# Start phase of the first layer: matmul order within a weight chunk, earlier high-part splits, a PE warm-up burst, and the order of PSUM evacuations against modulation steps

A Trainium2 kernel in Tile, reviewed for correctness before it was run.

## The reference

~~~python
import math
import jax, jax.numpy as jnp
from jax import lax
import numpy as np
D_MODEL = 2048
BATCH = 1
SEQ = 512
DEPTH = 2
D_MIX = D_MODEL
HEAD_DIM = 128
N_HEADS_A = 8
N_HEADS_B = 8
D_A = N_HEADS_A * HEAD_DIM
D_B = N_HEADS_B * HEAD_DIM
IDX_HEADS = 16
IDX_DIM = 64
TOPK_MAX = 256
Q_BLOCK = 128
RET_CHUNK = 128
N_BUCKETS = 32
MAX_EXACT = 16
MAX_DISTANCE = 128
ROPE_BASE = 10000.0
EPS = 1e-6
IN_SIZES = (D_A, HEAD_DIM, HEAD_DIM, D_A, IDX_HEADS * IDX_DIM, IDX_DIM, IDX_HEADS, D_B, D_B, D_B, D_B)
N_IN = 2 * D_A + 2 * HEAD_DIM + IDX_HEADS * IDX_DIM + IDX_DIM + IDX_HEADS + 4 * D_B
kernel_name = "hymba_dsa_retnet_hybrid"
def rmsnorm(x, g):
    xf = x.astype(jnp.float32)
    y = xf * lax.rsqrt(jnp.mean(xf * xf, axis=-1, keepdims=True) + EPS)
    return (y * g.astype(jnp.float32)).astype(x.dtype)
def head_groupnorm(x, g):
    xf = x.astype(jnp.float32)
    mu = jnp.mean(xf, axis=-1, keepdims=True)
    var = jnp.mean(jnp.square(xf - mu), axis=-1, keepdims=True)
    y = (xf - mu) * lax.rsqrt(var + EPS)
    B, S, H, D = x.shape
    return (y.reshape(B, S, H * D) * g.astype(jnp.float32)).astype(x.dtype)
def rotary(x, pos):
    half = x.shape[-1] // 2
    inv = ROPE_BASE ** (-jnp.arange(half, dtype=jnp.float32) / half)
    ang = pos.astype(jnp.float32)[..., None] * inv
    cos = jnp.cos(ang)[:, :, None, :]
    sin = jnp.sin(ang)[:, :, None, :]
    xf = x.astype(jnp.float32)
    x1, x2 = xf[..., :half], xf[..., half:]
    return jnp.concatenate([x1 * cos - x2 * sin, x1 * sin + x2 * cos], axis=-1).astype(x.dtype)
def t5_bucket(rel):
    rel = jnp.maximum(rel, 0)
    relf = jnp.maximum(rel, 1).astype(jnp.float32)
    large = MAX_EXACT + (jnp.log(relf / MAX_EXACT) / math.log(MAX_DISTANCE / MAX_EXACT)
                         * (N_BUCKETS - MAX_EXACT)).astype(jnp.int32)
    large = jnp.minimum(large, N_BUCKETS - 1)
    return jnp.where(rel < MAX_EXACT, rel, large)
def sparse_attention(q, k, v, q_idx, k_idx, w_idx, pos, rel_bias):
    B, S, H, Dh = q.shape
    n_blk = S // Q_BLOCK
    top_k = min(TOPK_MAX, S // 4)
    scale = HEAD_DIM ** -0.5
    key_pos = jnp.arange(S)
    def block(xs):
        qb, qib, wb, pb, start = xs
        t = start + jnp.arange(Q_BLOCK)
        dots = jnp.einsum('bqhd,bsd->bqhs', qib, k_idx).astype(jnp.float32)
        I = jnp.einsum('bqh,bqhs->bqs', wb.astype(jnp.float32), jax.nn.relu(dots))
        causal = key_pos[None, :] <= t[:, None]
        I = jnp.where(causal[None], I, -jnp.inf)
        _, sel = lax.top_k(I, top_k)
        valid = sel <= t[None, :, None]
        ks = jax.vmap(lambda kb, ib: kb[ib])(k, sel)
        vs = jax.vmap(lambda vb, ib: vb[ib])(v, sel)
        ps = jax.vmap(lambda pb_, ib: pb_[ib])(pos, sel)
        bias = rel_bias[t5_bucket(pb[:, :, None] - ps)]
        bias = jnp.moveaxis(bias, -1, 2).astype(jnp.float32)
        logits = jnp.einsum('bqhd,bqkd->bqhk', qb, ks).astype(jnp.float32) * scale + bias
        logits = jnp.where(valid[:, :, None, :], logits, -jnp.inf)
        p = jax.nn.softmax(logits, axis=-1).astype(v.dtype)
        return jnp.einsum('bqhk,bqkd->bqhd', p, vs)
    def to_blocks(a):
        return a.reshape((B, n_blk, Q_BLOCK) + a.shape[2:]).swapaxes(0, 1)
    xs = (to_blocks(q), to_blocks(q_idx), to_blocks(w_idx), to_blocks(pos),
          jnp.arange(n_blk) * Q_BLOCK)
    out = lax.map(block, xs)
    return out.swapaxes(0, 1).reshape(B, S, H, Dh)
def retention(q, k, v):
    B, S, H, D = q.shape
    C = RET_CHUNK
    nC = S // C
    log_g = jnp.log1p(-jnp.exp2(-5.0 - jnp.arange(H, dtype=jnp.float32)))
    i = jnp.arange(C, dtype=jnp.float32)
    diff = i[:, None] - i[None, :]
    dmask = jnp.where(diff >= 0, jnp.exp(log_g[:, None, None] * jnp.maximum(diff, 0.0)), 0.0)
    qc = q.astype(jnp.float32).reshape(B, nC, C, H, D)
    kc = k.astype(jnp.float32).reshape(B, nC, C, H, D)
    vc = v.astype(jnp.float32).reshape(B, nC, C, H, D)
    s_in = jnp.einsum('bnihd,bnjhd->bnhij', qc, kc) * dmask
    intra = jnp.einsum('bnhij,bnjhd->bnihd', s_in, vc)
    zeta = jnp.exp(log_g[None, :] * (C - 1.0 - i)[:, None])
    u = jnp.einsum('bnjhd,bnjhe->bnhde', kc * zeta[None, None, :, :, None], vc)
    g_chunk = jnp.exp(log_g * C)[None, :, None, None]
    def step(R, u_n):
        return g_chunk * R + u_n, R
    _, R_prev = lax.scan(step, jnp.zeros((B, H, D, D), jnp.float32), u.swapaxes(0, 1))
    R_prev = R_prev.swapaxes(0, 1)
    xi = jnp.exp(log_g[None, :] * (i + 1.0)[:, None])
    cross = jnp.einsum('bnihd,bnhde->bnihe', qc, R_prev) * xi[None, None, :, :, None]
    return (intra + cross).reshape(B, S, H, D)
def setup_inputs(seed: int = 0) -> dict:
    key = jax.random.key(seed)
    ks = jax.random.split(key, 12)
    f32 = jnp.float32
    x = jax.random.normal(ks[0], (BATCH, SEQ, D_MODEL), f32)
    c = jax.random.normal(ks[1], (BATCH, D_MODEL), f32)
    positions = jnp.broadcast_to(jnp.arange(SEQ, dtype=jnp.int32)[None, :], (BATCH, SEQ))
    rel_bias = 0.5 * jax.random.normal(ks[2], (N_BUCKETS, N_HEADS_A), f32)
    norm_gain = 1.0 + 0.05 * jax.random.normal(ks[3], (DEPTH, D_MODEL), f32)
    w_mod = 0.5 * D_MODEL ** -0.5 * jax.random.normal(ks[4], (DEPTH, D_MODEL, 3 * D_MODEL), f32)
    b_mod = 0.02 * jax.random.normal(ks[5], (DEPTH, 3 * D_MODEL), f32)
    w_in = D_MODEL ** -0.5 * jax.random.normal(ks[6], (DEPTH, D_MODEL, N_IN), f32)
    q_norm_gain = 1.0 + 0.05 * jax.random.normal(ks[7], (DEPTH, HEAD_DIM), f32)
    k_norm_gain = 1.0 + 0.05 * jax.random.normal(ks[8], (DEPTH, HEAD_DIM), f32)
    ret_norm_gain = 1.0 + 0.05 * jax.random.normal(ks[9], (DEPTH, D_B), f32)
    w_out = D_MIX ** -0.5 * jax.random.normal(ks[10], (DEPTH, D_MIX, D_MODEL), f32)
    return {"x": x, "c": c, "positions": positions, "rel_bias": rel_bias,
            "norm_gain": norm_gain, "w_mod": w_mod, "b_mod": b_mod, "w_in": w_in,
            "q_norm_gain": q_norm_gain, "k_norm_gain": k_norm_gain,
            "ret_norm_gain": ret_norm_gain, "w_out": w_out}
def reference(x, c, positions, rel_bias, norm_gain, w_mod, b_mod, w_in,
              q_norm_gain, k_norm_gain, ret_norm_gain, w_out):
    B, S, _ = x.shape
    split_points = [int(p) for p in np.cumsum(IN_SIZES)[:-1]]
    c_act = jax.nn.silu(c)
    for l in range(DEPTH):
        mod = c_act @ w_mod[l] + b_mod[l]
        shift, scale, gate = jnp.split(mod, 3, axis=-1)
        h = rmsnorm(x, norm_gain[l]) * (1.0 + scale[:, None, :]) + shift[:, None, :]
        proj = h @ w_in[l]
        q_a, k_a, v_a, g_a, q_i, k_i, w_i, q_b, k_b, v_b, g_b = jnp.split(proj, split_points, axis=-1)
        q_a = rmsnorm(q_a.reshape(B, S, N_HEADS_A, HEAD_DIM), q_norm_gain[l])
        k_a = rmsnorm(k_a, k_norm_gain[l])
        att = sparse_attention(q_a, k_a, v_a, q_i.reshape(B, S, IDX_HEADS, IDX_DIM), k_i, w_i,
                               positions, rel_bias)
        y_a = att.reshape(B, S, D_A) * jax.nn.silu(g_a)
        q_b = rotary(q_b.reshape(B, S, N_HEADS_B, HEAD_DIM), positions)
        k_b = rotary(k_b.reshape(B, S, N_HEADS_B, HEAD_DIM), positions) * (HEAD_DIM ** -0.5)
        ret = retention(q_b, k_b, v_b.reshape(B, S, N_HEADS_B, HEAD_DIM))
        y_b = head_groupnorm(ret, ret_norm_gain[l]).astype(x.dtype) * jax.nn.silu(g_b)
        y = jnp.concatenate([y_a, y_b], axis=-1) @ w_out[l]
        x = x + gate[:, None, :] * y
    return x
_drawn_inputs = setup_inputs
def setup_inputs(seed=0):
    import zlib
    import numpy as np
    out = dict(_drawn_inputs(seed))
    spreads = {}
    factors = {'rel_bias': 3.762,
     'norm_gain': 2.748,
     'b_mod': 2.718,
     'q_norm_gain': 8.0,
     'k_norm_gain': 8.0,
     'ret_norm_gain': 5.435}
    for name, (base, spread) in spreads.items():
        noise = np.random.default_rng([zlib.crc32(name.encode()), seed]).standard_normal(out[name].shape)
        drawn = base * np.exp(spread * noise) if base else spread * noise
        out[name] = __import__('jax').numpy.asarray(drawn.astype(out[name].dtype))
    for name, factor in factors.items():
        out[name] = (out[name] * factor).astype(out[name].dtype)
    return out
~~~

## The kernel before

This version passed the check below.

Parts that the change does not touch are left out, as marked.

~~~python
import math
from collections import deque
from contextlib import ExitStack
import numpy as np
import concourse.bass as bass
import concourse.tile as tile
from concourse import mybir
from concourse._compat import with_exitstack
F32 = mybir.dt.float32
F32R = mybir.dt.float32r
BF = mybir.dt.bfloat16
I32 = mybir.dt.int32
AF = mybir.ActivationFunctionType
OP = mybir.AluOpType
PSUM = bass.MemoryType.PSUM
DRAM = bass.MemoryType.DRAM
AX = mybir.AxisListType
P = 128
T = 512
NB = T // P
D = 2048
KT = D // P
DEPTH = 2
HA = 8
HB = 8
N_IN = 7504
QA, KA, VA, GA, QI, KI, WI, QB, KB, VB, GB = (
    0, 1024, 1152, 1280, 2304, 3328, 3392, 3408, 4432, 5456, 6480)
EPS = 1e-6
NEG = -1e30
REPL = -3e38
TOPK = 128
TI = T - TOPK
GBUFS = 28
QC = 256
W12, W11, W22, S3, S1, S2, S4 = range(7)
SEVEN = [("P1", W11, "B11"), ("P6", S2, "T2"), ("P7", S3, "T3"), ("P5", S1, "T1"),
         ("P2", W12, "B21"), ("P4", W22, "T4"), ("P3", S4, "B22")]
BUD = 4.0
MWBUFS = 2
MODN = [{"QA": 0.5, "GA": 1.0, "GB": 1.5, "OUT": 1.65}, {"QK": 0.5, "GA": 1.0}]
DEBUG = False
PLAN = [("S", 0, 0), ("E", 0, 0, 2, 0), ("S", 0, 1), ("E", 0, 0, 2, 1), ("E", 1, 0, 2),
        ("E", 2, 0, 2), ("E", 3, 0, 2), ("E", 4, 0, 3), ("E", 5, 0, 3), ("S", 1), ("E", 6, 0, 4), ("E", 7, 0, 4),
        ("E", 0, 2, 6), ("E", 1, 2, 6), ("S", 2), ("E", 2, 2, 8), ("E", 3, 2, 8), ("S", 3),
        ("S", 4), ("E", 6, 4, 12), ("E", 7, 4, 12), ("S", 5), ("E", 4, 3, 12), ("E", 5, 3, 12), ("S", 6), ("S", 7)]
NE = 8
EARLY = [max(it[3] for it in PLAN if it[0] == "E" and it[1] == i) for i in range(NE)]
FREE = (2, 3, 4)
RMOD = 4.0
RBIAS, KBIAS = 6.0, 3
REST = [(0, 2, k) for k in range(16)] + [(1, q, k) for k in range(16) for q in (0, 1)] + [(1, 2, k) for k in range(16)]
HVA = 2
M0AHEAD = 4
MX0 = 2
WA, WS, WL = 24, 4, 8
C_ID, C_C, C_CAUS, C_INV, C_THR, C_BLK, C_ONE, C_END = 0, 128, 144, 272, 273, 274, 278, 406
C_BM, C_NG, C_RG, C_QG, C_KG, C_RB, C_RS, C_TOP, C_ALL = 406, 502, 534, 550, 552, 554, 562, 570, 571
def shape_constants():
    cst = np.zeros((P, C_END), np.float32)
    cst[:, C_ID:C_ID + P] = np.eye(P, dtype=np.float32)
    q = np.arange(P)
    cst[:, C_CAUS:C_CAUS + P] = np.where(q[None, :] <= q[:, None], 0.0, NEG)
    half = 64
    inv = np.power(10000.0, -np.arange(half, dtype=np.float64) / half).astype(np.float32)
    cst[:, C_INV] = np.concatenate([inv, inv])
    thr = [-3e38] + [float(r) for r in range(1, 17)]
    for k in range(1, 16):
        thr.append(float(math.ceil(16.0 * 2.0 ** (3.0 * k / 16.0) - 1e-9)))
    cst[:, C_THR] = -np.tile((np.array(thr, np.float64) - 0.5).astype(np.float32), 4)
    for t in range(4):
        cst[32 * t:32 * t + 32, C_BLK + t] = 1.0
    cst[:, C_ONE:C_ONE + P] = 1.0
    dec = np.zeros((HB, P, T), np.float32)
    f = np.arange(T)[None, :] - np.arange(P)[:, None]
    for h in range(HB):
        lg = math.log1p(-2.0 ** (-5.0 - h))
        dec[h] = np.where(f >= 0, np.exp(lg * np.maximum(f, 0)) * P ** -0.5, 0.0)
    dec = np.concatenate([dec, dec[:, :, :256], np.zeros((HB, P, P), np.float32), dec[:, :, :P]], axis=2)
    return cst, dec
def laid_out(host):
    cst, dec = shape_constants()
    prm = np.zeros((P, C_ALL - C_END), np.float32)
    def put(c0, rows):
        prm[:, c0 - C_END:c0 - C_END + rows.shape[0]] = rows.T
    cst[:, C_C:C_C + KT] = host["c"].reshape(KT, P).T
    put(C_BM, host["b_mod"].reshape(DEPTH * 3 * KT, P))
    put(C_NG, host["norm_gain"].reshape(DEPTH * KT, P))
    put(C_RG, host["ret_norm_gain"].reshape(DEPTH * HB, P))
    put(C_QG, host["q_norm_gain"])
    put(C_KG, host["k_norm_gain"])
    rel = host["rel_bias"]
    put(C_RB, np.tile(rel, (4, 1)).T)
    put(C_RS, np.tile(np.concatenate([np.zeros_like(rel[:1]), rel[:31]]), (4, 1)).T)
    put(C_TOP, np.tile(rel[31], 16)[None])
    seq = [(0, q, k) for k in range(KT) for q in (0, 1)] + REST
    mod = np.stack([host["w_mod"][l][:, q * D + P * k:q * D + P * (k + 1)].T for l, q, k in seq])
    return {"xt": np.ascontiguousarray(host["x"].reshape(T, D).T), "positions": host["positions"].reshape(T),
            "wmod": mod, "w_in": host["w_in"], "w_out": host["w_out"],
            "const": np.concatenate([cst, prm], axis=1), "decay": dec}
class Group:
    def __init__(self, W, cols, kper, kind, nt, act, evac, pool="pj", pre=None, post=None, name="", kr=(0, KT), t0=0):
        self.W, self.cols, self.kper, self.kind, self.nt = W, cols, kper, kind, nt
        self.act, self.evac, self.pool, self.pre, self.post, self.name = act, evac, pool, pre, post, name
        self.N = sum(w for _, w in cols)
        self.k0, self.k1 = kr
        self.t0 = t0
        self.nch = (self.k1 - self.k0) // kper
        self.ps = None
        self.by_ch = {}
@with_exitstack
def hybrid_trunk(ctx, tc, xt, positions, wmod, w_in, w_out, cst_d, dec_d, out):
    nc = tc.nc
    arena = ctx.enter_context(tc.tile_pool(name="arena", bufs=1))
    ring = ctx.enter_context(tc.tile_pool(name="ring", bufs=3))
    gen = ctx.enter_context(tc.tile_pool(name="gen", bufs=GBUFS))
    small = ctx.enter_context(tc.tile_pool(name="small", bufs=1))
    psum = ctx.enter_context(tc.tile_pool(name="psum", bufs=4, space=PSUM))
    dram = ctx.enter_context(tc.tile_pool(name="dram", bufs=1, space=DRAM))
# ... lines 120 to 127 left out
    def G(name, dt=F32):
        return gen.tile([P, T], dt, name=name, tag="g")
    def gen_mw(name, dt=F32):
        return gen.tile([P, D], dt, name=name, tag="mw", bufs=MWBUFS)
    def MW():
        return gen_mw("mw")
    def PX(name):
        return psum.tile([P, T], F32, name=name, tag="px")
    def A(i, name, dt=F32):
        return arena.tile([P, T], dt, name=name, tag=f"A{i}")
    def sm(name, n, tag=None, bufs=1, dt=F32):
        return small.tile([P, n], dt, name=name, tag=tag or name, bufs=bufs)
# ... lines 140 to 144 left out
    posi = gen.tile([P, T], I32, name="posi", tag="g")
# ... lines 146 to 155 left out
    xs_d = [xt.rearrange("(k p) t -> k p t", p=P), dram.tile([KT, P, T], F32, name="xs1")]
    bias_d = dram.tile([NB, P, HA, T], F32, name="bias_d")
# ... lines 158 to 164 left out
    MD = [sm(f"md{l}", 3 * KT) for l in range(DEPTH)]
    MB = [sm(f"mb{l}", 3 * KT) for l in range(DEPTH)]
# ... lines 167 to 178 left out
    def fill(budget):
        spent = 0.0
        for g in list(tasks):
            if spent >= budget:
                break
            while True:
                r = next(g, None)
                if r is None:
                    tasks.remove(g)
                    break
                cost, again = r
                spent += cost
                if not again or spent >= budget:
                    break
    def need(flag):
        n = 0
        while flag not in flags:
            n += 1
            assert n < 10000 and tasks, flag
# ... lines 198 to 210 left out
    def seven_hi(i):
        if "sum" not in seven:
            seven["sum"] = sm("wsum", D, tag="cb")
        w, s = wf[i], seven["sum"][:, i % 2 * 1024:(i % 2 + 1) * 1024]
        h = ring.tile([P, 1024], F32R, name="wh", tag="wh")
# ... lines 216 to 228 left out
    def seven_lo(i):
        h, s, pieces = whl[i]
        lo = ring.tile([P, 1024], F32R, name="wl", tag="wl")
# ... lines 232 to 234 left out
        def part(q):
            if q < 3:
                return h[:, q * QC:(q + 1) * QC], lo[:, q * QC:(q + 1) * QC]
            c0 = (q - 3) * QC
            sh, sl, c = next(p for p in pieces if p[2].start <= c0 < p[2].stop)
            o = c0 - c.start
            return sh[:, o:o + QC], sl[:, o:o + QC]
        whl[i] = h, lo, part
    def load_chunk(i):
        g, ch = stream[i]
        t = G("wf") if i in FREE else ring.tile([P, 1024], F32, name="wf", tag="wf")
        if g.kind == "7":
            seven_load(t, g, ch)
            wf[i] = t
            return
        v = t[:, :g.kper * g.N].rearrange("p (k n) -> p k n", n=g.N)
        o = 0
        for c0, w in g.cols:
            src = g.W[(g.k0 + ch * g.kper) * P:(g.k0 + (ch + 1) * g.kper) * P, c0:c0 + w]
            dma(v[:, :, o:o + w], src.rearrange("(k p) n -> p k n", p=P))
            o += w
        wf[i] = t
    def split_hi(i):
        g, ch = stream[i]
        if g.kind == "7":
            seven_hi(i)
            return
        n = g.kper * g.N
        h = G("wh", F32R) if i in FREE else ring.tile([P, 1024], F32R, name="wh", tag="wh")
        act(h[:, :n], wf[i][:, :n], AF.Copy)
        whl[i] = h
    def split_lo(i):
        g, ch = stream[i]
        if g.kind == "7":
            seven_lo(i)
            return
        n = g.kper * g.N
        lo = G("wl", F32R) if i in FREE else ring.tile([P, 1024], F32R, name="wl", tag="wl")
        tt(lo[:, :n], wf.pop(i)[:, :n], f(whl[i][:, :n]), op=OP.subtract)
        whl[i] = (whl[i], lo)
    def ahead(nd, ns, nh=0):
        while st["dma"] < min(nd, len(stream)):
            load_chunk(st["dma"])
            st["dma"] += 1
        while st["hi"] < min(max(ns, nh), len(stream)):
            split_hi(st["hi"])
            st["hi"] += 1
            if st["split"] < ns:
                split_lo(st["split"])
                st["split"] += 1
        while st["split"] < min(ns, len(stream)):
            split_lo(st["split"])
            st["split"] += 1
    def step(budget=3.0, modn=2):
        i = st["i"]
        st["i"] += 1
        g, ch = stream[i]
        first, last = ch == 0, ch == g.nch - 1
        ahead(i + 5, i + 3)
        if g.pre:
            g.pre(ch)
        st["mod"] += modn
        if whl:
            state["gate"] = f(whl[max(whl)][1][:, :1])
        while st["mod"] >= 1.0:
            st["mod"] -= 1.0
            next(modgen, None)
        if not last:
            fill(budget)
        g.by_ch.get(ch, chunk_mm)(i)
        if g.post:
            g.post(ch)
        if last:
            fill(budget)
            if DEBUG:
                print(i, g.name, [t.__name__ for t in tasks])
    def chunk_mm(i, only=None, late=None):
        g, ch = stream[i]
        if g.ps is None:
            g.ps = [psum.tile([P, T], F32, name=f"pj{n}", tag=g.pool) for n in range(g.nt)]
        end = only is None or only == g.kper - 1
        last = end and ch == g.nch - 1
        wh, wl = whl.pop(i) if end else whl[i]
        for n in range(g.nt):
            for kk in range(g.kper) if only is None else (only,):
                k = g.k0 + ch * g.kper + kk
                ah, al = g.act(k)
                s0, s1 = k == g.k0, k == g.k1 - 1
                if g.kind == "t":
                    o = kk * g.N + n * P
                    q, ah, al = g.ps[n][:, :T - g.t0], ah[:, g.t0:], al[:, g.t0:]
                    mm(q, wh[:, o:o + P], ah, start=s0, stop=False)
                    mm(q, wh[:, o:o + P], al, start=False, stop=False)
                    mm(q, wl[:, o:o + P], ah, start=False, stop=s1)
                else:
                    q = g.ps[n][:, :g.N]
                    o = kk * g.N
                    mm(q, ah[:, n * P:(n + 1) * P], wh[:, o:o + g.N], start=s0, stop=False)
                    mm(q, ah[:, n * P:(n + 1) * P], wl[:, o:o + g.N], start=False, stop=False)
                    mm(q, al[:, n * P:(n + 1) * P], wh[:, o:o + g.N], start=False, stop=s1)
            if last:
                if late is None:
                    g.evac(n, g.ps[n])
                else:
                    late.append((g.evac, n, g.ps[n]))
        if last:
            g.ps = None
    def mod_add(l, q, k, w, lo=0, hi=D):
        init = mpart["t"] if lo else 0.0
        a = mod_col(l, q, k)
        if hi < D:
            a = mpart["t"] = sm("mp", 1, bufs=4)
        if "gate" in state:
            nc.gpsimd.tensor_copy(a, state["gate"])
        nc.vector.tensor_tensor_reduce(w[:, lo:hi], w[:, lo:hi], cb[:, lo:hi], scale=ng(l, k, 1) if q == 1 else 1.0,
                                       scalar=init, op0=OP.mult, op1=OP.add, accum_out=a)
    def mod_end(l, a, n):
        tt(MD[l][:, a:a + n], MD[l][:, a:a + n], MB[l][:, a:a + n], op=OP.add)
    mpart = {}
    steps0 = [(b, lo, lo + D // 2) for b in range(4) for lo in (0, D // 2)] + [(b, 0, D) for b in range(4, 2 * KT)]
    m0 = {"load": 0, "add": 0, "mw": 0}
    m0_tile, m0_last = {}, {}
    def mod0_loads(lim=None):
        while m0["load"] < len(steps0):
            n = m0["load"]
            b, lo, hi = steps0[n]
            done = steps0[m0["add"]][0] if m0["add"] < len(steps0) else 2 * KT
            if lim is not None and n >= lim or b >= done + M0AHEAD:
                break
            if lo == 0:
                keys = [("mw", m0["mw"] % MWBUFS)] + [("HP", j) for j in range(b // 4 + 1, KT // 2)]
                free = [k for k in keys if k not in m0_last or m0_last[k] < done - (b < 2 * KT - 4)]
                if not free:
                    break
                k = min(free, key=lambda k: m0_last.get(k, -1))
                if k[0] == "mw":
                    m0["mw"] += 1
                    m0_tile[b] = MW()
                else:
                    m0_tile[b] = arena.tile([P, D], F32, name="mw0", tag=f"HP{k[1]}")
                m0_last[k] = b
            dma(m0_tile[b][:, lo:hi], wmod[b][:, lo:hi])
# ... lines 377 to 408 left out
    HP = {}
    def HLT(k, name):
        if k % 2 == 0:
            HP[k // 2] = arena.tile([P, 4 * T], F32R, name=name, tag=f"HP{k // 2}")
# ... lines 413 to 415 left out
    def make_h(l, k, xt, rstd, between=None):
        u = G("u")
        hh, hl = HLT(k, "h")
        for c, r in zip(HALF, rstd) if isinstance(rstd, list) else [(slice(0, T), rstd)]:
            stt(u[:, c], xt[:, c], mod_col(l, 1, k), r, op0=OP.mult, op1=OP.mult)
            act(hh[:, c], u[:, c], AF.Identity, bias=mod_col(l, 0, k))
        if between:
            between()
# ... lines 424 to 431 left out
    YT = {}
    def put_seven(p, y0, y1):
        a, b = slice(0, QC), slice(QC, 2 * QC)
        hp = arena.tile([P, 4 * T], F32R, name="y", tag=f"HP{p}")
# ... lines 436 to 467 left out
    nc.vector.memset(wz, 0.0)
    def warm(n, on=None):
        if n:
            ps = PX("pw")
            if on is not None:
                mm(ps[:, P:P + 1], ones, on, start=True, stop=True)
            for _ in range(n):
                mm(ps[:, :P], wz, wz, start=True, stop=True)
    HALF = (slice(0, T // 2), slice(T // 2, T))
    def rstd_col(pss, n, then=None, tag="px"):
        r = sm("rcol", NB)
        nc.vector.tensor_reduce(r, pss[:, :n].rearrange("p (k j) -> p j k", j=NB), axis=AX.X, op=OP.add)
        act(r, r, AF.Sqrt, bias=eps, scale=1.0 / D)
        if then:
            then()
        nc.vector.reciprocal(r, r)
        state["prb"] = []
        for c in HALF:
            pb = psum.tile([P, T], F32, name="prb", tag=tag)[:, c]
# ... lines 487 to 494 left out
    X = {}
# ... lines 496 to 516 left out
    def make_h0(k, xr):
        hv = G("hv") if k < HVA else xr
        hh, hl = HLT(k, "h")
        act(hh, xr, AF.Identity, bias=mod_col(0, 0, k), scale=mod_col(0, 1, k))
        if k < HVA:
            ts(hv, xr, mod_col(0, 1, k), mod_col(0, 0, k), op0=OP.mult, op1=OP.add)
        else:
            act(hv, xr, AF.Identity, bias=mod_col(0, 0, k), scale=mod_col(0, 1, k))
        yield
        tt(hl, hv, f(hh), op=OP.subtract)
        Hh[k], Hl[k] = hh, hl
        yield
    def start():
        rot, bias = rot_tables(), bias_tables()
        for k in range(KT):
            load_x(k)
        dma(posi, bass.AP(tensor=positions.tensor, offset=positions.offset, ap=[[0, P], [1, T]]))
        mod0_loads(4)
        ahead(2, 0)
        mod0_loads(8)
        ahead(5, 0)
        warm(WA)
        act(cs, cst[:, C_C:C_C + KT], AF.Silu)
        act(sm("dummy", 1), cs[:, :1], AF.Sqrt, bias=eps, scale=0.0)
        bias_parts()
        pc = [bcast_c(i) for i in range(4)]
# ... lines 543 to 558 left out
        pss = psum.tile([P, T], F32, name="prs", tag="pj")
        ssq, col = G("ssq"), 0
        for k in range(KT):
# ... lines 562 to 565 left out
            if k % 3 == 0 and 0 < k < KT - 1:
                col = row_sums(pss, q, col)
                warm(WS if k < 12 else WL)
            elif k:
                tt(ssq, ssq, q, op=OP.add)
# ... lines 571 to 576 left out
        get_ind(0)
        ahead(3, 0, 1)
        mod0_add()
        mod0_add()
        begin(0)
        make_h(0, 0, X[0], state["prb"], lambda: ahead(3, 1))
        copy_rstd()
        ahead(3, 2)
        get_ind(1)
        flush()
        st.update(have=0, t=RMOD, tb=0.0, done=0)
        hgen, xr = {}, {}
        def get_xr(k):
            if k < KT and k not in xr:
                xr[k] = make_xr(k)
        def mod_step():
            if m0["add"] < len(steps0):
                b, lo, hi = steps0[m0["add"]]
                if b % 2 and hi == D:
                    get_xr(b // 2)
                k, end, size = mod0_add()
            else:
                end, size = False, 1
            for j in list(hgen):
                next(hgen.pop(j))
                st["have"] = j + 1
            if end:
                hgen[k] = make_h0(k, xr.pop(k))
                next(hgen[k])
                if k == 1:
                    next(hgen.pop(k))
                    st["have"] = k + 1
            return size
        st["have"] = 1
        ahead(7, 2)
        late, after = [], None
        for i, only, kend, cost in WORK:
            while st["have"] < kend:
                if DEBUG:
                    print("forced", i, st["have"], kend)
                mod_step()
            if kend == 2 and len(ind) == NEU:
                flags.add("early")
                ahead(5, 4)
                for u in range(1, NEU):
                    begin(u)
                    flush(1)
                flush()
                ind.clear()
            end = only is None or only == stream[i][0].kper - 1
            ahead(max(st["done"] + 3, i + 1), max(st["done"] + 1, i + 1))
            chunk_mm(i, only, late)
            st["done"] += end
            ns = st["done"] + 1 if end else 0
            ahead(0, 0, st["done"] + 2 if end else 0)
            st["t"] += cost
            unit = False
            if st["have"] >= KBIAS:
                if "pos" not in flags:
                    flags.add("pos")
                    next(bias)
                    for l in range(DEPTH):
                        ts(gqk[l], cst[:, C_QG + l:C_QG + l + 1], cst[:, C_KG + l:C_KG + l + 1], P ** -0.5,
                           op0=OP.mult, op1=OP.mult)
                st["tb"] += cost
                unit = st["tb"] >= RBIAS
                st["tb"] -= RBIAS * unit
            if unit:
                next(bias)
            ahead(ns + 3, ns)
            while st["t"] >= RMOD:
                st["t"] -= RMOD * mod_step()
            for ev, n, ps in late:
                ev(n, ps)
            late.clear()
            while stores and st["have"] > 1:
                stores.popleft()()
            if unit:
                next(bias)
        X.clear()
        st["i"] = NS
        while stores:
            stores.popleft()()
        spawn(rot)
        spawn(bias)
    def pre_l1(ch):
        for k in (2 * ch + 4, 2 * ch + 5):
            if 6 <= k < KT:
                make_h(1, k, X[k], state["rstd"])
        if ch == 7:
            X.clear()
    hp = {}
    def make_hh(k, hf):
        c = HALF[hf]
        if not hf:
            hp[k] = G("u")
            Hh[k], Hl[k] = HLT(k, "h")
        u = hp[k] if not hf else hp.pop(k)
        stt(u[:, c], X[k][:, c], mod_col(1, 1, k), state["prb"][hf], op0=OP.mult, op1=OP.mult)
        act(Hh[k][:, c], u[:, c], AF.Identity, bias=mod_col(1, 0, k))
        stt(Hl[k][:, c], u[:, c], mod_col(1, 0, k), f(Hh[k][:, c]), op0=OP.add, op1=OP.subtract)
    def s_halves(i):
        g = stream[i][0]
        w = [whl.pop(i + d) for d in range(3)]
        g.ps = [psum.tile([P, T], F32, name=f"pj{n}", tag=g.pool) for n in range(g.nt)]
        for hf in range(2):
            for d in range(3):
                for k in (2 * d, 2 * d + 1):
                    if hf or d:
                        make_hh(k, hf)
                for n in (2 * hf, 2 * hf + 1):
                    for kk in range(2):
                        ah, al = hact(2 * d + kk)
                        q, tb, o = g.ps[n][:, :g.N], slice(n * P, (n + 1) * P), slice(kk * g.N, (kk + 1) * g.N)
                        mm(q, ah[:, tb], w[d][0][:, o], start=d + kk == 0, stop=False)
                        mm(q, ah[:, tb], w[d][1][:, o], start=False, stop=False)
                        mm(q, al[:, tb], w[d][0][:, o], start=False, stop=False)
        copy_rstd()
    tab = {}
    stores = deque()
    def rot_tables():
# ... lines 698 to 726 left out
    def pos_tables():
# ... lines 728 to 731 left out
        for tl in range(4):
            act(pt[32 * tl:32 * tl + 32, :], p4[32 * tl:32 * tl + 32, tl, :], AF.Identity,
                bias=cst[32 * tl:32 * tl + 32, C_THR:C_THR + 1], scale=1.0)
        tab.update(pos=pos, pt=pt)
    def bias_parts():
# ... lines 737 to 752 left out
    UNITS = [(3, 0), (3, 1)]
    NEU = len(UNITS)
    UNITS += [(j, q) for j in range(NB) for q in range(8) if (j, q) not in UNITS]
    def indicators(j, q, tile_=None):
        w = P * (j + 1)
        ind = []
        for i in range(2):
            t = gen.tile([P, 2 * T], BF, name="ind", tag="g") if tile_ is None else tile_[:, 2 * T * i:2 * T * (i + 1)]
            for u in range(2):
                col = 32 * j + 4 * q + 2 * i + u
                v = t[:, u * T:u * T + w]
                act(v, tab["pos"][:, :w], AF.Sign, bias=tab["pt"][:, col:col + 1], scale=-1.0)
                ind.append(v)
        return ind
# ... lines 767 to 774 left out
    def unit_end(j, q, ps):
        w = P * (j + 1)
        bt = G("bt")
        act(bt[:, :w], ps[:, :w], AF.Identity, bias=tab["top"])
        def store():
            (dma if st["i"] else nc.gpsimd.dma_start)(out=bias_d[j].rearrange("(q r) h s -> q (r h) s", q=8)[q][:, :w], in_=bt[:, :w])
        stores.append(store)
    def bias_tables():
        todo = deque(UNITS[NEU:])
        def take(n):
            units = [todo.popleft() for _ in range(min(n, len(todo)))]
            t = gen.tile([P, 8 * T], BF, name="ind", tag="mw", bufs=MWBUFS) if n > 1 and units else None
# ... lines 787 to 789 left out
        while nxt:
            now, nxt = nxt, []
            if not st["i"]:
                nxt = take(1)
            done = [unit_mm(*u) for u in reversed(now)]
            if not st["i"]:
                yield 0.0, False
            for u in done:
# ... lines 798 to 802 left out
            yield 0.0, False
        flags.add("bias")
    def layer(l):
        W_in, W_out = w_in[l], w_out[l]
        first = l == 0
        L = {}
# ... lines 809 to 823 left out
        def s_task():
# ... lines 825 to 828 left out
            rk = sm("rk", NB)
            act(rk, ssk, AF.Sqrt, bias=eps, scale=1.0 / P)
            nc.vector.reciprocal(rk, rk)
            for j in range(NB):
# ... lines 833 to 856 left out
        SAB = {}
        def evac_qi(base):
            def ev(n, ps):
                nt = base + n
                sa = A(2 * nt, "sa", F32R)[:, :TI]
                sb = A(2 * nt + 1, "sb", F32R)[:, :TI]
                ps = ps[:, :TI]
                act(sa[0:64], ps[0:64], AF.Copy)
                act(sb[64:128], ps[64:128], AF.Copy)
                tt(sa[64:128], ps[0:64], f(sa[0:64]), op=OP.subtract)
                tt(sb[0:64], ps[64:128], f(sb[64:128]), op=OP.subtract)
                SAB[nt] = (sa, sb)
                spawn(idx_task(nt))
            return ev
        done_idx = []
        def idx_task(nt):
            while ("ki", l) not in flags:
                yield 0.0, False
            sa, sb = SAB.pop(nt)
            for j in range(1, NB):
                w = P * (j + 1)
# ... lines 878 to 884 left out
                for hd in range(2):
                    r = G("relu")
                    act(r[:, :w], pp[hd][:, :w], AF.Relu)
                    c0 = j * 16 + 2 * nt + hd
                    stt(a[:, :w], r[:, :w], L["WI"][:, c0:c0 + 1], a[:, :w], op0=OP.mult, op1=OP.add)
                yield 2 * (w + 66) / 960, False
            done_idx.append(nt)
            if len(done_idx) == 8:
                flags.add(("idx", l))
# ... lines 894 to 909 left out
        def evac_vb(half):
            def ev(j, ps):
                m = sm("vm", 4, bufs=2 * NB)
                t = G("vc")
# ... lines 914 to 916 left out
                vc[half, j] = t, m
            return ev
        def evac_qk(g):
            got = {}
            def ev(n, ps):
                if n == 0 and first:
                    need("rot")
# ... lines 924 to 931 left out
                if n == 3:
                    spawn(rot_task(g, got))
            return ev
        def rot_task(g, got):
            hl = {}
# ... lines 937 to 950 left out
        def ret_task(h, q, k):
            (qh, ql), (kh, kl) = q, k
            while h > 0 and ("sc", l, h - 1) not in flags:
                yield 0.0, False
            dk, dk2 = G("dec"), G("dec2")
# ... lines 956 to 959 left out
            for j in range(NB):
                v, m = vc[h // 4, j]
                v, m = v[:, o:o + P], m[:, h % 4:h % 4 + 1]
                act(vh[:, j * P:(j + 1) * P], v, AF.Identity, bias=m)
                stt(vl[:, j * P:(j + 1) * P], v, m, f(vh[:, j * P:(j + 1) * P]), op0=OP.add, op1=OP.subtract)
            yield 0.8, True
            S = {}
# ... lines 967 to 1014 left out
            mm(ps, onesr, sql, start=False, stop=True)
            act(sq, ps, AF.Sqrt, bias=eps, scale=1.0 / P)
            r = G("rinv")
            nc.vector.reciprocal(r, sq)
# ... lines 1019 to 1023 left out
        Y = {}
        def evac_qa(g):
            got = {}
            def ev(j, ps):
                if j == 0:
                    need(("sc", l, HB - 1))
# ... lines 1030 to 1036 left out
                if j == NB - 1:
                    spawn(rq_task(g, got))
            return ev
        def rq_task(g, got):
            rq = got["ss"]
            act(rq, rq, AF.Sqrt, bias=eps, scale=1.0 / P)
            nc.vector.reciprocal(rq, rq)
            for j in range(NB):
                q3 = got[j].rearrange("p (h d) -> p h d", d=P)
                tt(q3, q3, rq[:, 4 * j:4 * j + 4].unsqueeze(2).to_broadcast([P, 4, P]), op=OP.mult)
            yield 2.4, False
            while ("mask", l) not in flags or "bias" not in flags:
                yield 0.0, False
            for n in range(4):
# ... lines 1051 to 1059 left out
                if n == 3:
                    got.clear()
                yield 0.6, n % 2 == 0
        pairs = {}
        def att_task(h, qh, ql):
            bt = {}
            for key, js in (("a", (0, 1)), ("b", (2,)), ("c", (3,))):
                t = G("bias")
                o = 0
                for j in js:
# ... lines 1070 to 1073 left out
            yield 0.0, False
            while h > 0 and ("att1", l, h - 1) not in flags:
                yield 0.0, False
            Lt = {}
# ... lines 1078 to 1084 left out
            def soft(j, ps, o):
# ... lines 1086 to 1092 left out
                ts(mx, mx, -1.0, None, op0=OP.mult)
                act(v, v, AF.Exp, bias=mx, accum_out=su)
                nc.vector.reciprocal(su, su)
                Lt[j] = (v, su)
# ... lines 1097 to 1117 left out
            PT = {}
# ... lines 1119 to 1149 left out
        def evac_g(base):
            def ev(n, ps):
                k = base + n
                need(("att", l, k) if k < 8 else ("ret", l, k - 8))
                s = G("silu")
                act(s, ps, AF.Silu)
                tt(Y[k], Y[k], s, op=OP.mult)
            return ev
        def post_seven(ch):
            for p in (ch - 1,) if 0 < ch < 7 else (6, 7) if ch == 7 else ():
                put_seven(p, Y.pop(2 * p), Y.pop(2 * p + 1))
        def seven_chunk(i):
            g, ch = stream[i]
            if g.ps is None:
                g.ps = {}
                for n, (prod, _, _) in enumerate(SEVEN):
                    t = psum.tile([P, T], F32, name="p7", tag="px" if n < 4 else "pj")
                    own = g.end and prod == "P3"
                    u = psum.tile([P, T], F32, name="p7", tag="pj") if own else t
# ... lines 1169 to 1172 left out
            for prod, q, b in SEVEN:
                for m in range(2):
                    _, dst, own = g.ps[prod]
                    c = slice(m * P, (m + 1) * P)
                    for part, k in zip(parts, chs):
                        (wh, wl), (bh, bl) = part(q), YT[k][b]
                        stop = k == g.nch - 1 and (own or m == 1)
                        mm(dst[m], wh[:, c], bh, start=k == 0 and (own or m == 0), stop=False)
                        mm(dst[m], wh[:, c], bl, start=False, stop=False)
                        mm(dst[m], wl[:, c], bh, start=False, stop=stop)
                    if last and own:
                        seven_fin(g, prod, m)
                if last:
                    if prod in g.fin and not own:
                        for m in range(2):
                            seven_fin(g, prod, m)
# ... lines 1189 to 1228 left out
        def seven_out(g, prod):
# ... lines 1230 to 1241 left out
            elif prod == "P5":
# ... lines 1243 to 1248 left out
                seven_put(g, 1, 1, v)
            elif prod not in g.fin:
                i, v = (0, u.pop("1")) if prod == "P2" else (1, u.pop("3"))
                tt(v, ps, v, op=OP.add)
# ... lines 1253 to 1266 left out
        def evac_out(g):
            def ev(n, ps):
                k = 4 * g + n
                t = A(k, "xn") if first else G("xo")
# ... lines 1271 to 1281 left out
                else:
                    dma(out[k * P:(k + 1) * P, :], t)
            return ev
        def out_halves(i):
            g = stream[i][0]
# ... lines 1287 to 1289 left out
            for hf, c in enumerate(HALF):
                q = [G("sq") for _ in range(2)]
                for n in range(4):
                    k = KT - 4 + n
                    ps = psum.tile([P, T], F32, name="po", tag=("px", "pj")[hf])[:, :nh]
                    for kk in range(4):
                        wh, wl = w[kk // 2]
                        kt = KT - 4 + kk
                        (ah, al), o = hact(kt), kk % 2 * g.N + n * P
                        mm(ps, wh[:, o:o + P], ah[:, c], start=kk == 0, stop=False)
                        mm(ps, wh[:, o:o + P], al[:, c], start=False, stop=False)
                        mm(ps, wl[:, o:o + P], ah[:, c], start=False, stop=kk == 3)
                    t = X[k]
                    stt(t[:, c], ps, mod_col(l, 2, k), t[:, c], op0=OP.mult, op1=OP.add)
# ... lines 1304 to 1313 left out
                nc.vector.tensor_reduce(r, pss[:, :6].rearrange("p (k j) -> p j k", j=2), axis=AX.X, op=OP.add)
                act(r, r, AF.Sqrt, bias=eps, scale=1.0 / D)
                nc.vector.reciprocal(r, r)
                pb = PX("prb")[:, c]
                for j in range(2):
                    mm(pb[:, j * P:(j + 1) * P], r[:, j:j + 1].to_broadcast([P, P]), ident, start=True, stop=True)
                state["prb"].append(pb)
                if not hf:
                    make_hh(0, 0)
                    make_hh(1, 0)
            ss.clear()
        gs = []
        S = Group(W_in, [(KA, 256), (KI, 80)], 2, "tok", 4, hact, evac_s, pre=None if first else pre_l1, name="S")
        part = {}
        def keep(key, w):
            def ev(n, ps):
                t = G("part")[:, :w]
                act(t, ps[:, :w], AF.Copy)
                part[key, n] = t
            return ev
        def joined(keys, evac, w, base=0):
            def ev(n, ps):
                t = G("join")[:, :w]
                tt(t, ps[:, :w], part.pop(keys[n]), op=OP.add)
                evac(base + n, t)
            return ev
        if first:
            def more(key, w):
                def ev(n, ps):
                    t = part[key, n]
                    tt(t, ps[:, :w], t, op=OP.add)
                return ev
            made = {}
            for it in PLAN:
                only = None
                if it[0] == "S":
                    if ("S", it[1]) not in made:
                        made["S", it[1]] = len(gs)
                        gs.append((S, it[1]))
                    ids = [made["S", it[1]]]
                    only = it[2] if len(it) > 2 else None
                else:
                    _, i, a, b = it[:4]
                    only = it[4] if len(it) > 4 else None
                    if (i, a, b) not in made:
                        cols = [(QI + 256 * i, 256)] if i < 4 else [(QB + P * (i - 4), P), (KB + P * (i - 4), P)]
# ... lines 1360 to 1411 left out
    WORK = []
# ... lines 1413 to 1424 left out
_INS = ["x", "c", "positions", "rel_bias", "norm_gain", "w_mod", "b_mod", "w_in",
        "q_norm_gain", "k_norm_gain", "ret_norm_gain", "w_out"]
def kernel(**inputs):
# ... lines 1428 to 1431 left out
    for name, a in laid_out({n: np.ascontiguousarray(inputs[n]) for n in _INS}).items():
        arrays[f"in_{name}_dram"] = a
        args.append(nc.dram_tensor(f"in_{name}_dram", a.shape, mybir.dt.from_np(a.dtype),
                                   kind="ExternalInput").ap())
    args.append(nc.dram_tensor("out_0_dram", (D, T), F32, kind="ExternalOutput").ap())
# ... lines 1437 to 1441 left out
~~~

## The change

The change aims to keep TensorE busy and clocked up while the first layer starts. When evacuations are deferred, `chunk_mm` runs all outputs of one k-slice before moving to the next slice. The high parts of chunks 4 and 5 are split earlier, and 36 dummy matmuls are issued after the early bias units. Bias-unit results and early chunk results now leave PSUM before the modulation reductions, so that banks return sooner.

~~~diff
--- before.py
+++ after.py
@@ -52,9 +52,9 @@
 REST = [(0, 2, k) for k in range(16)] + [(1, q, k) for k in range(16) for q in (0, 1)] + [(1, 2, k) for k in range(16)]
 HVA = 2
 M0AHEAD = 4
 MX0 = 2
-WA, WS, WL = 24, 4, 8
+WA, WS, WL, WK = 24, 4, 8, 36
 C_ID, C_C, C_CAUS, C_INV, C_THR, C_BLK, C_ONE, C_END = 0, 128, 144, 272, 273, 274, 278, 406
 C_BM, C_NG, C_RG, C_QG, C_KG, C_RB, C_RS, C_TOP, C_ALL = 406, 502, 534, 550, 552, 554, 562, 570, 571
 def shape_constants():
     cst = np.zeros((P, C_END), np.float32)
@@ -314,25 +314,33 @@
             g.ps = [psum.tile([P, T], F32, name=f"pj{n}", tag=g.pool) for n in range(g.nt)]
         end = only is None or only == g.kper - 1
         last = end and ch == g.nch - 1
         wh, wl = whl.pop(i) if end else whl[i]
+        kks = range(g.kper) if only is None else (only,)
+        def product(n, kk):
+            k = g.k0 + ch * g.kper + kk
+            ah, al = g.act(k)
+            s0, s1 = k == g.k0, k == g.k1 - 1
+            if g.kind == "t":
+                o = kk * g.N + n * P
+                q, ah, al = g.ps[n][:, :T - g.t0], ah[:, g.t0:], al[:, g.t0:]
+                mm(q, wh[:, o:o + P], ah, start=s0, stop=False)
+                mm(q, wh[:, o:o + P], al, start=False, stop=False)
+                mm(q, wl[:, o:o + P], ah, start=False, stop=s1)
+            else:
+                q = g.ps[n][:, :g.N]
+                o = kk * g.N
+                mm(q, ah[:, n * P:(n + 1) * P], wh[:, o:o + g.N], start=s0, stop=False)
+                mm(q, ah[:, n * P:(n + 1) * P], wl[:, o:o + g.N], start=False, stop=False)
+                mm(q, al[:, n * P:(n + 1) * P], wh[:, o:o + g.N], start=False, stop=s1)
+        if late is not None:
+            for kk in kks[:-1]:
+                for n in range(g.nt):
+                    product(n, kk)
+            kks = kks[-1:]
         for n in range(g.nt):
-            for kk in range(g.kper) if only is None else (only,):
-                k = g.k0 + ch * g.kper + kk
-                ah, al = g.act(k)
-                s0, s1 = k == g.k0, k == g.k1 - 1
-                if g.kind == "t":
-                    o = kk * g.N + n * P
-                    q, ah, al = g.ps[n][:, :T - g.t0], ah[:, g.t0:], al[:, g.t0:]
-                    mm(q, wh[:, o:o + P], ah, start=s0, stop=False)
-                    mm(q, wh[:, o:o + P], al, start=False, stop=False)
-                    mm(q, wl[:, o:o + P], ah, start=False, stop=s1)
-                else:
-                    q = g.ps[n][:, :g.N]
-                    o = kk * g.N
-                    mm(q, ah[:, n * P:(n + 1) * P], wh[:, o:o + g.N], start=s0, stop=False)
-                    mm(q, ah[:, n * P:(n + 1) * P], wl[:, o:o + g.N], start=False, stop=False)
-                    mm(q, al[:, n * P:(n + 1) * P], wh[:, o:o + g.N], start=False, stop=s1)
+            for kk in kks:
+                product(n, kk)
             if last:
                 if late is None:
                     g.evac(n, g.ps[n])
                 else:
@@ -616,14 +624,15 @@
                     print("forced", i, st["have"], kend)
                 mod_step()
             if kend == 2 and len(ind) == NEU:
                 flags.add("early")
-                ahead(5, 4)
+                ahead(5, 4, 6)
                 for u in range(1, NEU):
                     begin(u)
                     flush(1)
                 flush()
                 ind.clear()
+                warm(WK)
             end = only is None or only == stream[i][0].kper - 1
             ahead(max(st["done"] + 3, i + 1), max(st["done"] + 1, i + 1))
             chunk_mm(i, only, late)
             st["done"] += end
@@ -643,17 +652,21 @@
                 st["tb"] -= RBIAS * unit
             if unit:
                 next(bias)
             ahead(ns + 3, ns)
+            if unit:
+                next(bias)
+            def empty():
+                for ev, n, ps in late:
+                    ev(n, ps)
+                late.clear()
+            if kend <= 2:
+                empty()
             while st["t"] >= RMOD:
                 st["t"] -= RMOD * mod_step()
-            for ev, n, ps in late:
-                ev(n, ps)
-            late.clear()
+            empty()
             while stores and st["have"] > 1:
                 stores.popleft()()
-            if unit:
-                next(bias)
         X.clear()
         st["i"] = NS
         while stores:
             stores.popleft()()
~~~

## The check

The check is the build for the chip, then a run in the instruction-level simulator with its race detector on. The run must end, and the outputs must be finite and agree with the reference within bounds. The ways it can end:

A. it passes
B. a data race: two accesses to the same memory (SBUF, PSUM or DRAM) that nothing orders, a PSUM bank conflict among them
C. a semaphore race: a wait that different increments can meet, or an increment or clear that is not ordered with a wait and can change what the wait sees
D. deadlock or hang: instructions wait on each other for ever, whether the build finds the cycle, the simulator stops, or the run times out
E. NaN or inf turns up in an output or on the way
F. wrong values: finite, but they differ from the reference by more than the check allows
G. a read of memory that was never written or still holds another tile's data, or an access out of bounds
H. the build refuses the kernel: no space, an operand or instruction that the hardware rules do not allow, or a check of the builder such as low-precision accumulation
I. the chip stops the program with an error

## The review, before the run

**Matmul order and PSUM accumulation.** The new path runs `for kk in kks[:-1]: for n in range(g.nt): product(n, kk)`, then the last `kk` with `n` outermost. Several accumulation groups are now open at once. Each `g.ps[n]` is its own `[P, T]` fp32 tile, which is one 2 KiB bank. The PSUM page of the Trainium skill says that a starting matmul clears bits only in its own bank and the quadrants it writes. A `start=s0` on `ps[1]` therefore cannot disturb `ps[0]`.

Within a bank `kk` still ascends and the three products keep their order. `s0` and `s1` depend only on `k`, so the sums are unchanged. With `only` set, `kks` is a one-element tuple, `kks[:-1]` is empty and `kks[-1:]` holds the element. A `range` also slices correctly. Callers outside `start` pass no `late` and keep the old order.

**`ahead(5, 4, 6)`.** The doubtful point is that `nd` is 5 while `split_hi(5)` reads `wf[5]`. The earlier `ahead(7, 2)` has already set `st["dma"]` to 7, so chunks 0 to 6 are loaded. Chunks 2, 3 and 4 are in `FREE` and use `gen`. The ring tag `wh` sees chunks 0, 1 and 5, which fill exactly its three slots. Chunk 6 is split only later, through `st["done"] + 2`, after chunk 0 has been consumed. The low splits stop at 4, and `chunk_mm` is preceded by an `ahead` reaching at least `i + 1`. No AP is therefore unpacked as a pair.

**`warm(WK)` and the `px` slots.** There are four slots. At this point the partly accumulated chunk 1 holds two, the second early unit one, and `pw` the fourth. The `prb` tiles take slots of tag `pj` here, so they hold none of these. `copy_rstd()` precedes the loop.

`pw` is never read and is freed after its last matmul. The next early group takes the slots of the unit and of `pw`. The unit's evacuation by `flush()` comes earlier in the code. Each dummy matmul has `start=True, stop=True` and `wz` is memset.

**Bias unit moved ahead of the late evacuations.** The two `next(bias)` calls keep their number and order, so the generator state is the same. The matmul call still precedes `ahead(ns + 3, ns)` and the end call follows it. At the unit's first PSUM write, the current group holds at most two `px` slots. Earlier groups and units have evacuations earlier in the code, so the unit makes at most three of four.

**`gen` slots.** This is the place that deserves the least trust, because 28 slots are shared and some code is not shown.
- `bt` now comes before the `part` tiles and any `g` tiles of the modulation steps; before, it came after them.
- Writing `bt` needs only the unit's PSUM, and its release needs only its store. Neither depends on a later `g` tile.
- The store now goes out in the same item, so `bt` lives no longer than before.
- The persistent load peaks at about 16 `part` tiles, plus position and rstd tiles, two or four indicators and `bt`.
- The early extra is one `wh` for chunk 4, when few `part` tiles exist.

No cycle appears.

**`empty()`.** It runs once or twice, and `late.clear()` prevents a second evacuation. For `kend <= 2` the evacuations precede the modulation steps and depend on none of them. For larger `kend` they stay after those steps.

**Stores to `bias_d`.** Each unit writes its own `(j, q)` rows. Readers still wait on the `bias` flag, and Tile tracks the `bt` dependency. A store moved one item earlier still follows its `act` in code.

**Safe in a line each.** No new explicit semaphore. No changed shapes, dtypes or constants. No new operand forms for the build to refuse. Closures read `late`, `wh`, `wl` and `g` while they hold the right values.

Chances: A 0.88, B 0.02, C 0.01, D 0.04, E 0.005, F 0.015, G 0.01, H 0.015, I 0.005.

Forecast: A

## The result

The version passed the check. It also gave the right result on a Trainium2 chip.

## Which parts matter

Each of these was run through the same check:

- the change without its part at lines 318 to 334 (from `for n in range(g.nt):`) of the kernel before: passed the check
- the change without its part at lines 620 to 620 (from `ahead(5, 4)`) of the kernel before: passed the check

## Why

The version passed the check and gave the right result on a Trainium2 chip. Two parts were also removed one at a time: the `chunk_mm` rewrite, and the third argument of `ahead(5, 4, 6)`. Both versions passed, so neither part is needed for the pass. The lines below say what the printed code shows about the safety of the full change.

**Open accumulation groups.** With `late` given, all outputs of one k-slice run before the next slice, so several groups are open together. Each `g.ps[n]` is its own `[P, T]` fp32 tile, which is 2 KiB per partition and one bank. The Trainium skill's "PSUM — Partial Sum Buffer" says a starting matmul clears the written-bits of its own bank only. Per bank, `k` still rises and `s0`, `s1` depend on `k` alone, so each sum is built as before. Two groups packed into one bank would have broken this: the second `start=s0` would make the first group's next matmul overwrite its partial sum.

**Splitting ahead of loading.** `ahead(5, 4, 6)` asks for the high part of chunk 5 while its load limit is 5. It is safe because `ahead(7, 2)` runs before the loop, so `st["dma"]` is already 7 and `wf[5]` exists. Without that earlier call, `split_hi(5)` would find no entry while the kernel was being built.

The ring's `wh` tag has three slots. Chunks 2, 3 and 4 are in `FREE` and use the `gen` pool, so chunks 0, 1 and 5 fill the ring exactly. From then on `st["hi"]` is 6, and `ahead(0, 0, st["done"] + 2 if end else 0)` first passes 6 when `st["done"]` is 5. By then chunk 0 has been popped by `chunk_mm`. A third argument of 7 would place the first write of a fourth ring `wh` before the last matmuls of chunk 0 in code order. The new tile would wait for a slot whose release lies further on. That variant was not run.

**High parts without low parts.** After this call `whl[4]` and `whl[5]` are single tiles. `chunk_mm` unpacks a pair, but the line before it is `ahead(max(st["done"] + 3, i + 1), max(st["done"] + 1, i + 1))`, which finishes the low split of chunk `i` first.

**The warm-up tile.** `warm(WK)` takes one slot of the four-slot tag `px`. Nothing reads `pw`, so its slot comes free after its last matmul. The call `flush()`, whose body is not printed and which the review takes for the unit's evacuation, stands before it in the code. What else holds `px` there depends partly on lines left out.

**Bias unit and evacuations.** Each item with `unit` set still makes two `next(bias)` calls in the same order. The modulation steps, the evacuations and the store loop that stood between them now follow the second call, and the shown code of `mod_step` does not advance `bias`. Such an item comes no earlier than `st["have"]` reaching `KBIAS`, which is 3, so the store loop's test `st["have"] > 1` holds and `bt` is stored in the same item. `empty()` clears `late`, so its second call cannot evacuate anything twice.

**Not settled.** The version without `warm(WK)` and the version without the moved evacuations were not run. The peak use of the 28 `gen` slots cannot be counted in full from the lines printed. No timing is shown, so any gain in speed is open.

## On a chip

This version gave the right result on a Trainium2 chip, so here that question is closed for the run made. In general a simulator pass does not show whether the warm-up burst raises the TensorE clock: the skill page on TensorE ties the clock to a free-running activity window of about 3.4 µs, and no timing is shown here.

## The review in hindsight

The forecast was right. The deciding steps were the bank argument and the slot count for `wh`. The review gave each `g.ps[n]` a bank of its own and noted that `kk` still ascends within it. It then saw the mismatch in `ahead(5, 4, 6)`, where the high split runs past the load limit, and closed it with the earlier `ahead(7, 2)`. The count "chunks 0, 1 and 5, which fill exactly its three slots" holds up.

Two places rest on less than they seem to. The `px` count assumes that the partly accumulated chunk 1 holds two slots, but the group's pool and tile count are set in lines left out. The `gen` peak of "about 16 `part` tiles" is an estimate for the same reason, and the review did mark that pool as the least trusted place.

The statement that the store "now goes out in the same item" was given without its condition. The condition is met, because `KBIAS` is 3 and the store loop needs only `st["have"] > 1`.

## What to carry to other kernels

When a loop over outputs and k-slices is turned inside out, check that every accumulation group opened at the same time with a start flag of its own has its own PSUM bank or writes its own quadrants, and that the start flag stands on the first matmul issued to each such group and the stop flag on its last. When a prefetch or split runs further ahead, find the line that has already loaded its source, and count the ring slots up to the last use of the oldest tile. When evacuations or generator calls move, check that the calls of each generator keep their number and order, that nothing moved needs what now comes after it, and that a list drained twice is cleared.
